# A change to a kernel

A Trainium2 kernel in raw Bass. Each change is traced through the code before it is run; then its result is given, and at the end why.

## The inputs

From the reference program:

~~~python
D_MODEL = 1024
BATCH = 1
SEQ = 256
DEPTH = 1
MEM_LEN = 256
D_CONV = D_MODEL
CONV_KERNEL = 31
D_SHORT = D_MODEL
SHORT_KERNEL = 3
D_POOL = D_MODEL
POOL_WINDOWS = (2, 4, 8, 16)
N_POOL_GROUPS = 4
POOL_GROUP = D_POOL // N_POOL_GROUPS
N_BRANCHES = 3
D_IN_PROJ = 2 * D_CONV + 3 * D_SHORT + D_POOL + N_BRANCHES * D_MODEL
N_XHEADS = 4
XHEAD_DIM = D_MODEL // N_XHEADS
N_EXPERTS = 32
TOP_K = 4
D_EXPERT = D_MODEL
SWIGLU_LIMIT = 7.0
SWIGLU_ALPHA = 1.702
EXPERT_BLOCK = 128
DEEPNORM_ALPHA = float((2 * DEPTH) ** 0.25)
DEEPNORM_BETA = float((8 * DEPTH) ** -0.25)
LN_EPS = 1e-5
DEPTH_2 = 2
HEAD_DIM = 64
N_SB_HEADS = 8
N_MOBA_HEADS = 8
N_ATT_HEADS = N_SB_HEADS + N_MOBA_HEADS
ATT_W = N_ATT_HEADS * HEAD_DIM
SB_QBLOCK = 128
MOBA_BLOCK = 256
MOBA_TOPK = 3
MOBA_QBLOCK = 32
N_RET_HEADS = 4
RET_DK = D_MODEL // N_RET_HEADS
RET_DV = 2 * RET_DK
RET_QK_W = N_RET_HEADS * RET_DK
RET_V_W = N_RET_HEADS * RET_DV
RET_CHUNK = 128
D_FF = -(-8 * D_MODEL // 768) * 256
def setup_inputs(seed=0):
    out = dict(first_inputs(seed))
    for name, value in second_inputs(seed + 1).items():
        if name != "x":
            out[name + "_2"] = value
    return out
def setup_inputs(seed=0):
    import zlib
    import numpy as np
    out = dict(_drawn_inputs(seed))
    spreads = {}
    factors = {'mem_ln_g': 4.962,
     'mem_ln_b': 2.891,
     'ln_a_b': 4.214,
     'b_a_out': 3.791,
     'b_gu': 8.0,
     'b_down': 8.0,
     'ret_gn_2': 2.883}
    for name, (base, spread) in spreads.items():
        noise = np.random.default_rng([zlib.crc32(name.encode()), seed]).standard_normal(out[name].shape)
        drawn = base * np.exp(spread * noise) if base else spread * noise
        out[name] = __import__('jax').numpy.asarray(drawn.astype(out[name].dtype))
    for name, factor in factors.items():
        out[name] = (out[name] * factor).astype(out[name].dtype)
    return out
~~~

## The kernel

This version passes the check below. Parts that the changes do not touch are left out, as marked.

~~~python
from contextlib import ExitStack
import concourse.bass as bass
import numpy as np
from concourse import mybir
F32 = mybir.dt.float32
F32R = mybir.dt.float32r
I32 = mybir.dt.int32
U32 = mybir.dt.uint32
ALU = mybir.AluOpType
ACT = mybir.ActivationFunctionType
AX_X = mybir.AxisListType.X
P = 128
D = 1024
T = 256
DC = D // P
TT = T // P
# ... lines 17 to 21 left out
BANKS = 4
TAPS_A, TAPS_B = 31, 3
# ... lines 24 to 26 left out
NEXP, TOPK = 32, 4
CAP = 64
# ... lines 29 to 32 left out
LN_EPS, RMS_EPS, GN_EPS = 1e-5, 1e-6, 1e-5
# ... lines 34 to 42 stand in the diff
PARAMS = [("b_in", 72), ("conv_a_w", TAPS_A * DC), ("conv_b_w", TAPS_B * DC), ("mem_ln_g", DC), ("mem_ln_b", DC),
          ("conv_a_b", DC), ("ln_a_g", DC), ("ln_a_b", DC), ("b_a_out", DC), ("pool_scale", DC), ("ln1_g", DC),
          ("ln1_b", DC), ("ln2_g", DC), ("ln2_b", DC), ("c_2", DC),
          ("norm_gains_2", 4 * DC), ("ret_gn_2", 16), ("ada_b_2", 96), ("b_gu", NEXP * 16)]
# ... lines 47 to 66 left out
        self.freed = []
# ... lines 68 to 71 left out
class Plan:
    def __init__(self):
        self.tiles = []
        self.units = []
# ... lines 76 to 97 left out
        b.units = []
# ... lines 99 to 126 left out
    def turn(self):
        b = Block()
        b.groups = [self.groups + q for q in range(4)]
        self.groups += 4
        for g in b.groups:
            self.products += 1
            self.done[g] = self.products
        return b
def build_program(nc, a, consts1, consts2, decay, params, rows, out):
    with ExitStack() as ctx:
        def sb(name, shape, dt=F32):
            return ctx.enter_context(nc.sbuf_tensor(name, shape, dt))
        sems = {}
        def sem(name):
            if name not in sems:
                sems[name] = ctx.enter_context(nc.semaphore(name))
            return sems[name]
        bank = [ctx.enter_context(nc.psum_tensor(f"bank{i}", [P, 512], F32)) for i in range(4)]
        pair = [ctx.enter_context(nc.psum_tensor(f"pair{i}", [P, 1024], F32)) for i in range(2)]
# ... lines 146 to 167 left out
        ones_at = sb("ones_at", [P, 32 + ADA_SUMS - 1])
# ... lines 169 to 178 left out
        def split_big(i, chunks=DC, at=0):
# ... lines 180 to 185 left out
        ident = k1("ident")
# ... lines 187 to 207 left out
        ada = []
        def ada_tiles(n):
# ... lines 210 to 219 stand in the diff
            branch_gate[name, i] = plan.block([(w_in, O_G + off + 512 * i, 512)])
# ... lines 221 to 229 left out
        pool_tile.freed = [("mm_done", plan.products)]
# ... lines 231 to 263 left out
        N1, PRODUCTS1, UNITS1 = len(plan.tiles), plan.products, len(plan.units)
        plan.shift = 2
        qkv_w, ret_w = a["att_w_qkv_2"][0], a["ret_w_in_2"][0]
        turn_h = [plan.turn()]
        aq, ak, av = [], [], []
# ... lines 269 to 277 stand in the diff
        ak.append(plan.block([(qkv_w, D + 512, 512)]))
        a_outs = plan_groups(1)
        rope_groups = plan_groups(2)
        a_outs += plan_groups(1)
# ... lines 282 to 288 stand in the diff
        gate_up, down = [], []
        def plan_feed_forward(layer):
            w = a["ffn_w_gate_up_2"][layer]
            turn_h.append(plan.turn())
# ... lines 293 to 319 left out
        evac = [sem(f"evacuated{i}") for i in range(BANKS)]
# ... lines 321 to 389 left out
        h_tok, acc = tokens(8), tokens(2)
# ... lines 391 to 395 left out
        actT = cut(e0 + 3584, 512).rearrange("p (c j) -> p c j", c=DC)
        last_actT = cut(e0, 512).rearrange("p (c j) -> p c j", c=DC)
        y_s, GT = cut(e0 + 4096, 512), cut(e0 + 4608, 256)
# ... lines 399 to 402 left out
        gateT = cut(r0 + 512, 256)
        bdown = cv_pad[:, :, :].rearrange("p c t -> p (c t)")[:, RH * T:RH * T + D]
# ... lines 405 to 415 left out
        nrounds = sb("nrounds", [P, 2], I32)
# ... lines 417 to 427 left out
        stats = small[:, 0:24].rearrange("p (i b s) -> p i b s", i=TT, b=2)
        moments = small[:, 24:28].rearrange("p (i m) -> p i m", i=TT)
        inv, warm = small[:, 30:32], small[:, 63:64]
        NSB = 8
        attn2, q2, kk2 = big(1), big(3), big(4)
# ... lines 433 to 444 left out
        rot_t = [cut(DC * T + 1024 * i, 1024).rearrange("p (h t) -> p h t", h=RH) for i in range(2)]
# ... lines 446 to 452 stand in the diff
        def ada_cols(s):
            n = len(ADA_SETS[s])
            return ada_bank[s][:, 0:4 * n].rearrange("p (q i) -> p q i", q=4)
        def mod_cols(s):
            i = ADA_SETS[s]
# ... lines 458 to 471 left out
        def split(name, src, high, low, turned=False):
# ... lines 473 to 488 left out
        s_h = [split("h0", big(6), x_high[:, :, :], x_low[:, :, :], True)]
# ... lines 490 to 495 left out
        def units_of(*blocks):
            return [u.n for b in blocks for u in b.units]
# ... lines 498 to 517 left out
        t_h = [Turn(turn_h[k], x_tok, scol(k), mcol(k // 2, 3 * (k % 2)), big(6), inv_diag) for k in range(4)]
# ... lines 519 to 635 left out
        def _(pe):
            def open_group(g):
                if g >= BANKS:
                    pe.wait_ge(evac[g % BANKS], g // BANKS)
                return bank[g % BANKS]
# ... lines 641 to 645 left out
            def feature(b, x, units=(0, 1, 2, 3, 4, 5), turned=None):
                for u in [b.units[i] for i in units if i < len(b.units)]:
                    g = b.groups[u.j]
                    acc_bank = open_group(g) if u.k0 == 0 else bank[g % BANKS]
                    pe.wait_ge(sem("w_low" if u.n else "first_low"), u.n + 1)
                    high, low = high_part(u), low_part(u)
                    if turned and u is b.units[0]:
                        first, pieces = splits[turned][0:2]
                        m = list(TURNED).index(turned)
                        for ch in range(2):
                            for k in range(u.kc):
                                if ch == 0 and k == 0:
                                    pe.wait_ge(sem("x_high"), first + 2)
                                if ch == 0:
                                    pe.wait_ge(sem(("turned_high_a", "turned_high_v")[k // 4]), 4 * m + k % 4 + 1)
                                for n, w in enumerate((high, low)):
                                    pe.matmul(acc_bank[:, ch * T:(ch + 1) * T], w[:, k, ch * P:(ch + 1) * P], x[0][:, k, :],
                                              start=k + n + ch == 0, stop=False, skip_group_check=True)
                        for k in range(u.kc):
                            if k % 4 == 0:
                                pe.wait_ge(sem("x_split"), first + 3 + k // 4)
                            for ch in range(2):
                                mm = pe.matmul(acc_bank[:, ch * T:(ch + 1) * T], high[:, k, ch * P:(ch + 1) * P],
                                               x[1][:, k, :], start=False, stop=k == b.kc - 1, skip_group_check=True)
                        mm.then_inc(sem("mm_done"), 1)
                        continue
                    for ch in range(2):
                        for k in range(u.kc):
                            kk = u.k0 + k
                            if u.n == 0 and ch == 0 and k == 4:
                                pe.wait_ge(sem("w_low"), 1)
                            if ch == 0 and u.j == 0 and kk == b.kc // 2 and x[2]:
                                pe.wait_ge(sem("x_split"), x[2])
                            for n, (w, xs) in enumerate(((high, x[0]), (high, x[1]), (low, x[0]))):
                                mm = pe.matmul(acc_bank[:, ch * T:(ch + 1) * T], w[:, k, ch * P:(ch + 1) * P],
                                               xs[:, kk, :], start=kk + ch + n == 0, stop=kk == b.kc - 1 and n == 2,
                                               skip_group_check=True)
                    mm.then_inc(sem("mm_done"), 1)
            def token(b, x, ready=None, units=(0, 1, 2, 3, 4, 5)):
# ... lines 685 to 688 left out
                for u, i in steps:
# ... lines 690 to 694 left out
                    for k in range(u.kc):
# ... lines 696 to 698 left out
                        if i == 0 and ready is not None:
                            name, before, chunks = ready
                            pe.wait_ge(sem(name), before + kk // chunks + 1)
# ... lines 702 to 705 left out
            def turn(t, between=None):
                for i in range(TT):
                    if i and between:
                        between()
                    pe.wait_ge(sem("tok_ready"), TT * t.n + i + 1)
                    for h in range(2):
                        turned = open_group(t.block.groups[2 * i + h])
                        for k in range(4):
                            c = 4 * h + k
                            x, dst = t.src[:, i, c * P:(c + 1) * P], turned[:, k * P:(k + 1) * P]
                            if t.scale:
                                mm = pe.matmul(dst, x, t.scale[i], start=True, stop=True)
                            else:
                                mm = pe.transpose(dst, x, ident)
                        mm.then_inc(sem("mm_done"), 1)
# ... lines 721 to 725 left out
            def norm_mean(n):
                for c in range(DC):
                    mm = pe.matmul(bank[4][:, 0:T], n.mean[:, :], n.src[:, c, :], start=c == 0, stop=c == DC - 1)
                mm.then_inc(sem("ln_mean"), 1)
            def norm_var(n):
                for c in range(DC):
                    if c % (DC // 2) == 0:
# ... lines 733 to 754 stand in the diff
                pe.wait_ge(sem("ada_taken"), s + 1)
                for q in range(4):
                    mm = pe.matmul(ada_cols(s)[:, q, :], ada_acc[:, q * P:(q + 1) * P], rows4[:, 0:len(ADA_SETS[s])],
                                   start=True, stop=True)
                mm.then_inc(sem("ada_reduced"), 1)
# ... lines 760 to 883 left out
            pe.matmul(bank[2][:, 0:NEXP], ones[:, :], mask[:, 1, :], start=False, stop=True).then_inc(sem("r_totals"), 1)
# ... lines 885 to 911 left out
            def turn_halves(it):
                for b in range(2):
                    pe.wait_ge(sem("m_gus"), it * 2 + (b + 1))
                    fours = gu_s[b].rearrange("p (m j) -> p j m", j=4)
                    for c in range(4):
                        mm = pe.transpose(bank[2 + b][:, c * P:(c + 1) * P], fours[:, c, :], ident)
                    mm.then_inc(sem("m_guturn"), 1)
            def turn_gates(e, dst=bank[5]):
                pe.wait_ge(sem("m_gsel"), e + 1)
# ... lines 921 to 927 stand in the diff
                    pe.wait_ge(sem("m_act"), e * 2 + (1 + t))
# ... lines 929 to 935 stand in the diff
                s, loads_in = place(e, t)
                pe.wait_ge(sem("m_act"), e * 2 + (1 + t))
                for j in range(4):
                    if j == 0:
                        pe.wait_ge(held_loaded[s], (loads_in + 1) * 16)
                    elif t and j == 2:
# ... lines 942 to 957 stand in the diff
                pe.wait_ge(sem("m_acc"), it * 4)
# ... lines 959 to 961 left out
# ... lines 962 to 971 stand in the diff
            expert_gate_up(0, range(RING))
            ada_reduce(0)
            pe.wait_ge(sem("r_gates"), 1)
            for i in range(TT):
                mm = pe.matmul(bank[5][0:NEXP, i * P:(i + 1) * P], gates[:, i, :], ident, start=True, stop=True)
# ... lines 977 to 982 left out
# ... lines 983 to 989 stand in the diff
# ... lines 990 to 992 left out
                scatter(e)
# ... lines 994 to 997 left out
# ... lines 998 to 1024 stand in the diff
                wait_evac(pe, aq[0].groups[p // 2])
                wait_evac(pe, ak[0].groups[p // 2])
# ... lines 1027 to 1088 left out
            def soft_out(m):
# ... lines 1090 to 1093 left out
                dst = open_group(g) if m % 2 == 0 else bank[g % BANKS]
# ... lines 1095 to 1097 left out
                                    soft_t[m % 2][:, j, :])
# ... lines 1099 to 1111 stand in the diff
            sb_scores(3)
            token(av[0], s_h[0], units=(1,))
            feature(aq[1], s_h[0], units=(0,))
# ... lines 1115 to 1125 left out
            feature(ak[1], s_h[0], units=(1,))
            sb_out(2)
            sb_out(3)
            token(av[1], s_h[0], units=(0,))
# ... lines 1130 to 1150 stand in the diff
                token(b, s_attn2)
            def feed_forward(layer):
                turn(t_h[2 * layer + 1])
                for i, b in enumerate(gate_up[layer]):
                    feature(b, s_h[2 * layer + 1], turned=None if i else ("h1", "h3")[layer])
# ... lines 1156 to 1184 left out
            def ret_turned(h):
                pe.wait_ge(sem("gn_x"), h + 1)
                for q, g in enumerate(ret_turn[h]):
                    dst = open_group(g)
                    for ch in range(2):
                        for i in range(TT):
                            f = RV * h + P * (2 * q + ch)
# ... lines 1192 to 1200 stand in the diff
            token(rv[2], s_h[2])
            ret_out(0)
            token(rv[3], s_h[2], units=(0,))
            ret_out(1)
            token(rv[3], s_h[2], units=(1,))
# ... lines 1206 to 1219 left out
        def _(act):
            steps = [0]
            def link(ins):
                steps[0] += 1
                ins.then_inc(sem("act_step"), 1)
                act.wait_ge(sem("act_step"), steps[0])
            highs = [0]
            def high_until(n):
                while highs[0] <= n:
# ... lines 1229 to 1232 left out
                    nc.scalar.activation(high_part(u), raw_part(u), ACT.Copy).then_inc(sem("w_high"), 1)
                    highs[0] += 1
            def split_high(name, turned=None, which=None):
                first, pieces, src, high, _ = splits[name]
                if first:
                    act.wait_ge(sem("x_split"), first)
                for k in which or range(pieces):
                    if turned:
                        wait_evac(act, turned.groups[k])
                    nc.scalar.activation(piece(high, k, pieces), piece(src, k, pieces), ACT.Copy).then_inc(sem("x_high"), 1)
# ... lines 1243 to 1246 left out
            def group(g, op):
# ... lines 1248 to 1250 left out
                ins.then_inc(evac[g % BANKS], 1)
# ... lines 1252 to 1255 left out
            def root(i, eps_col):
                stds[0] += 1
                act.wait_ge(sem("spread"), i + 1 + spreads[0])
                nc.scalar.activation(inv[:, i:i + 1], moments[:, i, 1:2], ACT.Sqrt,
                                     bias=eps[:, eps_col:eps_col + 1]).then_inc(sem("std"), 1)
                spreads[0] += 2 * i
            spreads, adds = [0], [0]
            def sum_squares(i, o=None):
                adds[0] += 1
                act.wait_ge(sem("resid"), adds[0])
                if o is None:
                    link(nc.scalar.activation(junk, x_tok[:, i, :], ACT.Square, accum_out=sums[:, 2 + i:3 + i]))
                    return
                link(nc.scalar.activation(junk[:, 0:512], x_tok[:, i, 512 * o:512 * (o + 1)], ACT.Square,
                                          accum_out=sums[:, 2 * o + i:2 * o + i + 1]))
                if o == 0:
                    link(nc.scalar.activation(sums[:, i:i + 1], sums[:, i:i + 1], ACT.Identity, scale=1.0 / D,
                                              bias=eps[:, 1:2]))
            def rms_root(i, whole=False):
                stds[0] += 1
                nc.scalar.activation(inv[:, i:i + 1], sums[:, 2 + i:3 + i], ACT.Sqrt, scale=1.0 / D,
                                     bias=eps[:, 1:2] if whole else sums[:, i:i + 1]).then_inc(sem("std"), 1)
            def ready_roots():
                nc.scalar.activation(warm, eps[:, 0:1], ACT.Sqrt)
            def turn_out(t, i):
# ... lines 1281 to 1284 left out
                ins.then_inc(evac[g % BANKS], 1)
# ... lines 1286 to 1292 left out
            def turn_out_last(t, name):
# ... lines 1294 to 1302 left out
                ins.then_inc(evac[g % BANKS], 1)
# ... lines 1304 to 1308 left out
            def gate_row_in(n):
                for o in range(2):
                    act.wait_ge(sem("gate_mm"), 2 * n + o + 1)
                    nc.scalar.activation(gate_row[:, 512 * o:512 * (o + 1)], bank[gate_banks[n][o]][:, :],
                                         ACT.Copy).then_inc(sem("gate_row"), 1)
# ... lines 1314 to 1325 left out
            def norm_square(n, blocks=None):
                if n.c:
                    act.wait_ge(sem("ln_cen"), n.c)
                for i, c in enumerate(halves(n.src)):
                    if blocks:
                        wait_evac_all(act, blocks[i:i + 1])
                    nc.scalar.activation(n.sq[:, c, :], n.src[:, c, :], ACT.Square).then_inc(sem("ln_sq"), 1)
            def norm_std(n):
                act.wait_ge(sem("ln_var"), n.n)
                if n.n > 1:
# ... lines 1336 to 1342 stand in the diff
                if s:
                    act.wait_ge(sem("ada_reduced"), s)
                nc.scalar.activation(ada_acc, ada_bank[s][:, :], ACT.Copy).then_inc(sem("ada_taken"), 1)
            act.wait_ge(sem("consts_set"), 3)
            nc.scalar.activation(warm, eps[:, 0:1], ACT.Copy)
            first = plan.units[0]
            for k in range(2):
# ... lines 1350 to 1352 left out
                nc.scalar.activation(high_part(first)[:, 4 * k:4 * k + 4, :], raw_part(first)[:, 4 * k:4 * k + 4, :],
                                     ACT.Copy).then_inc(sem("w_high" if k else "first_high"), 1)
# ... lines 1355 to 1452 left out
            def x_in(h):
                act.wait_ge(sem("x_out"), h + 1)
                nc.scalar.activation(attn[:, 2 * h:2 * h + 2, :].rearrange("p c t -> p (c t)"), bank[h][:, :],
                                     ACT.Copy).then_inc(sem("x_oT"), 1)
# ... lines 1457 to 1484 left out
            def rows_in(it):
                act.wait_ge(sem("m_gather"), it + 1)
                nc.scalar.activation(xg_s, bank[4][:, :], ACT.Copy).then_inc(sem("m_xg"), 1)
            def inputs_in(it):
                act.wait_ge(sem("m_xturn"), it + 1)
                nc.scalar.activation(xgT.rearrange("p h c j -> p c h j"),
                                     bank[6][:, :].rearrange("p (c h j) -> p c h j", c=4, h=2),
                                     ACT.Copy).then_inc(sem("m_xgT"), 1)
            def halves_in(it):
                act.wait_ge(sem("tiles_taken"), taken(it, RING - 1) + 1)
                for b in range(2):
                    nc.scalar.activation(gu_s[b], bank[b][:, :], ACT.Copy).then_inc(sem("m_gus"), 1)
# ... lines 1497 to 1501 left out
                                         ACT.Sigmoid, scale=SWISH).then_inc(sem("m_sig"), 1)
# ... lines 1503 to 1511 stand in the diff
            act.wait_ge(sem("r_gateT"), 1)
            nc.scalar.activation(gateT[0:NEXP, :], bank[5][0:NEXP, 0:T], ACT.Copy).then_inc(sem("r_gateT_in"), 1)
# ... lines 1514 to 1519 left out
            with act.Fori(0, rest) as e:
# ... lines 1521 to 1523 left out
                gates_in(e)
# ... lines 1525 to 1547 stand in the diff
                turn_rms(t_h[2 * layer + 1], ("h1", "h3")[layer])
                for i, b in enumerate(gate_up[layer]):
# ... lines 1550 to 1554 left out
                    nc.scalar.activation(ff_s[i % 2], bank[g % BANKS][:, :], ACT.Silu).then_inc(evac[g % BANKS], 1)
# ... lines 1556 to 1558 left out
            def sb_copy(p):
                act.wait_ge(sem("a_z"), p + 1)
                nc.scalar.activation(a_z[p], heads2[p % 2], ACT.Copy, scale=HD ** -0.5).then_inc(sem("a_zs"), 1)
# ... lines 1562 to 1570 left out
            def sb_in(k):
                act.wait_ge(sem("a_o"), 2 * k + 2)
                nc.scalar.activation(attn2[:, 2 * k:2 * k + 2, :].rearrange("p c t -> p (c t)"),
                                     bank[a_outs[k] % BANKS][:, :], ACT.Copy).then_inc(evac[a_outs[k] % BANKS], 1)
# ... lines 1575 to 1583 left out
            def soft_turned(m):
# ... lines 1585 to 1587 left out
                nc.scalar.activation(soft_t[m % 2], heads2[1], ACT.Copy).then_inc(sem("b_pT"), 1)
            def soft_in(k):
                act.wait_ge(sem("b_o"), 2 * k + 2)
# ... lines 1591 to 1597 stand in the diff
            sb_copy(1)
# ... lines 1599 to 1625 left out
                wait_evac(act, g)
# ... lines 1627 to 1635 stand in the diff
            soft_in(1)
            for g in b_outs:
                wait_evac(act, g)
            split_high("attn2", which=(1,))
            high_until(units_of(ao[0])[1])
            first_squares(ao)
# ... lines 1642 to 1644 left out
            high_until(units_of(rq[0])[1])
# ... lines 1646 to 1652 stand in the diff
                                     bias=eps[:, 2:3]).then_inc(sem("gn_std"), 1)
# ... lines 1654 to 1659 left out
            def ret_silu(h, j):
                g, c = rg[h].groups[j], 4 * h + 2 * j
                complete(g)
                nc.scalar.activation(ret_g[:, c:c + 2, :].rearrange("p c t -> p (c t)"), bank[g % BANKS][:, :],
                                     ACT.Silu).then_inc(evac[g % BANKS], 1)
            def ret_high(h):
                act.wait_ge(sem("ret_gated"), h + 1)
                nc.scalar.activation(ret_split[0][:, 4 * h:4 * h + 4, :], ret_g[:, 4 * h:4 * h + 4, :],
                                     ACT.Copy).then_inc(sem("ret_high"), 1)
# ... lines 1669 to 1703 left out
        def _(dve):
            steps = [0]
            def link(ins):
                steps[0] += 1
                ins.then_inc(sem("dve_step"), 1)
                dve.wait_ge(sem("dve_step"), steps[0])
            V = nc.vector
            lows = [0]
            def low_until(n):
                while lows[0] <= n:
                    u = plan.units[lows[0]]
                    dve.wait_ge(sem("w_high"), u.n + 1)
                    V.tensor_tensor(low_part(u), raw_part(u), high_part(u).bitcast(F32), ALU.subtract).then_inc(sem("w_low"), 1)
                    lows[0] += 1
            def split_low(name, which=None):
                first, pieces, src, high, low = splits[name]
                for k in which or range(pieces):
                    dve.wait_ge(sem("x_high"), first + k + 1)
                    V.tensor_tensor(piece(low, k, pieces), piece(src, k, pieces), piece(high, k, pieces).bitcast(F32),
                                    ALU.subtract).then_inc(sem("x_split"), 1)
# ... lines 1724 to 1730 left out
            def norm_finish(n, affine=True):
# ... lines 1732 to 1734 left out
                for i, half_chunks in enumerate(halves(mid)):
                    src, m = n.src[:, half_chunks, :], mid[:, half_chunks, :]
# ... lines 1737 to 1747 left out
            def conv_until(n):
                while taps[0] < n:
                    m = taps[0]
                    pair, tap, c = m // (2 * TAPS_A), m % (2 * TAPS_A) // 2, 2 * (m // (2 * TAPS_A)) + m % 2
# ... lines 1752 to 1774 left out
            def measure(i, b, src):
                V.bn_stats(stats[:, i, b, :], src[:, i, 512 * b:512 * (b + 1)]).then_inc(sem("measured"), 1)
                measures[0] += 1
            measures = [0]
            spreads, inverses = [0], [0]
            def spread(i):
                dve.wait_ge(sem("measured"), measures[0])
# ... lines 1782 to 1792 left out
            def scale_diag(t, i):
                invert(i)
                V.tensor_scalar(t.scale[i], ident, inv[:, i:i + 1], None, ALU.mult).then_inc(sem("tok_ready"), 1)
# ... lines 1796 to 1801 left out
            def turn_out_last(t, name):
                g, parts = turned_part(t, 1, 1)
                dve.wait_ge(sem("mm_done"), plan.done[g])
                first, _, src, high, low = splits[name]
# ... lines 1806 to 1850 left out
            V.memset(ones_at[:, ADA_SUMS - 1:ADA_SUMS], 1.0).then_inc(sem("ones_at"), 1)
# ... lines 1852 to 2104 left out
            for q in range(4):
                i, f = q // 2, slice((q % 2) * 512, (q % 2 + 1) * 512)
                V.tensor_scalar(acc[:, i, f], h_tok[:, i, f], ALPHA, None, ALU.mult).then_inc(sem("m_acc"), 1)
            dve.wait_ge(sem("m_acc"), 4)
# ... lines 2109 to 2113 left out
                ins.then_inc(sem("m_gsel"), 1)
# ... lines 2115 to 2135 left out
            def accumulate(e):
                for q in range(4):
                    dve.wait_ge(sem("m_scatter"), e * 4 + (q + 1))
                    i, f = q // 2, slice((q % 2) * 512, (q % 2 + 1) * 512)
                    V.tensor_tensor(acc[:, i, f], acc[:, i, f], bank[4 + q][:, :], ALU.add).then_inc(sem("m_acc"), 1)
                dve.wait_ge(sem("m_acc"), e * 4 + 8)
# ... lines 2142 to 2144 left out
            with dve.Fori(0, rest) as e:
# ... lines 2146 to 2148 left out
                activate(e + 1, 0)
# ... lines 2150 to 2185 stand in the diff
                    dve.wait_ge(sem("x_split"), splits[name][0] + splits[name][1])
                if n:
                    dve.wait_ge(sem("gate_mm"), 2 * n)
                for c in range(DC):
                    ins = V.tensor_scalar(gate_diag[:, c * P:(c + 1) * P], ident, mcol(layer, j)(c), None, ALU.mult)
# ... lines 2191 to 2203 left out
            def ada_in(s):
# ... lines 2205 to 2216 stand in the diff
                        dve.wait_ge(loaded[t.slot], t.loaded)
                        if m >= 4:
                            dve.wait_ge(sem("ada_row"), m // 4)
                        V.tensor_scalar(dst, w, c, None, ALU.mult).then_inc(sem("ada_sum"), 1)
                    else:
                        dve.wait_ge(sem("ada_sum"), ada_steps[0])
                        V.scalar_tensor_tensor(out=dst, in0=w, scalar=c, in1=dst, op0=ALU.mult,
                                               op1=ALU.add).then_inc(sem("ada_sum"), 1)
# ... lines 2225 to 2240 left out
            def rope(n):
                X, c, g = (q2, kk2)[n // 2], 4 + 2 * (n % 2), rope_groups[n]
                dve.wait_ge(sem("rope_mm"), n + 1)
                V.tensor_tensor(half(rope_t), half(bank[g % BANKS][:, :]), bcast(k2("rope_sin", T), 2),
                                ALU.mult).then_inc(evac[g % BANKS], 1)
# ... lines 2246 to 2260 left out
            def soft_scale(m):
# ... lines 2262 to 2264 left out
                for i in range(2):
                    s = soft[k][:, :, P * i:P + 2 * P * i]
                    r = bsum[k][:, 2 * i:2 * i + 2].rearrange("p (h o) -> p h o", o=1).to_broadcast([P, 2, P + P * i])
# ... lines 2268 to 2274 stand in the diff
            sb_abs(1)
# ... lines 2276 to 2302 left out
            soft_mask(3)
# ... lines 2304 to 2314 stand in the diff
                        low_until(max(plan.unit_of[g], ahead(g) - o))
# ... lines 2316 to 2318 left out
                        V.tensor_tensor(k, bank[g % BANKS][:, :], gate_row[:, 512 * o:512 * (o + 1)],
                                        ALU.mult).then_inc(evac[g % BANKS], 1)
# ... lines 2321 to 2337 left out
            def feed_forward(layer):
                low_until(units_of(gate_up[layer][0])[1])
                gate_diags(2 * layer + 1, layer, 5, ("h1", "h3")[layer])
                for i, b in enumerate(gate_up[layer]):
# ... lines 2342 to 2347 left out
                    V.tensor_tensor(ff_h[i % 2], bank[g % BANKS][:, :], ff_s[i % 2],
                                    ALU.mult).then_inc(evac[g % BANKS], 1)
# ... lines 2350 to 2380 left out
            for n_, (X, blocks) in enumerate(((q2, rq), (kk2, rk))):
# ... lines 2382 to 2390 left out
                link(V.tensor_tensor(x1, x1, rot_t[0], ALU.subtract))
# ... lines 2392 to 2399 stand in the diff
                dve.wait_ge(sem("ret_omm"), h + 1)
                for i in range(TT):
                    ins = V.bn_stats(gn_stats[:, h, i, :], bank[4 + 2 * (h % 2) + i][:, :])
# ... lines 2403 to 2422 left out
            for h in range(RH):
                low_until(units_of(rg[h + 1] if h + 1 < RH else ro[0])[1])
                for q, g in enumerate(ret_turn[h]):
# ... lines 2426 to 2432 left out
                    ins.then_inc(evac[g % BANKS], 1)
# ... lines 2434 to 2451 left out
                G.memset(gateT[rows, :], 0.0).then_inc(sem("rest_zero"), 1)
# ... lines 2453 to 2513 left out
~~~

## The check

Each version is built for the chip and then run in the instruction-level simulator with its race detector on. The run must end, and the outputs must be finite and agree with the reference within bounds. A version can fail by a data race, a semaphore race, a deadlock, NaN or inf, wrong values, a read of memory that it has not written, or a refusal by the build. The simulator fills memory that was never written with NaN and refuses most reads of bytes that still belong to an earlier tile. The race detector takes semaphore waits and drains, with what follows from them, as order. Queue order serves between TensorE's matmuls and transposes, except in the row-tile case below; on another engine it does not order a compute instruction's write after an earlier compute instruction's read, whatever the distance. It also counts as data races, when nothing orders them, two engines on one PSUM bank and 32-partition quadrant, reads included; two matmuls from different row tiles of one tiling mode into one bank and quadrant; and two Pool instructions in which different Q7 cores both read or both write the same 16 partitions, the cores being counted from each operand's start partition. A wait on an engine's compute instruction covers its earlier compute instructions. Most reads of SBUF or PSUM bytes last written under another tensor's name are refused, padding included.

## Change 1, to the kernel above

~~~diff
--- before.py
+++ after.py
@@ -34,9 +34,9 @@
 NEG = -1e30
 FF = 2816
 FC = FF // P
-BIAS = (2, 3, 5, 6)
-ADA_SETS = (range(0, 12), range(12, 14), range(14, 16), range(16, 24))
-ADA_SUMS = len(ADA_SETS[3])
+BIAS_ROUND = 1
+ADA_SETS = (range(0, 12), range(12, 16), range(16, 24))
+ADA_SUMS = len(ADA_SETS[2])
 ADA_WIDTH = 12
 HD = 64
 RH, RV = 4, 512
@@ -210,10 +210,10 @@
             for _ in range(n):
                 i = len(ada)
                 t = plan.tile([(a["ada_w_2"][i // 12][:, (i % 12) * 512:(i % 12) * 512 + 512], 0, DC)])
-                if i < ADA_SETS[3].start:
+                if i < ADA_SETS[2].start:
                     t.freed = [("ada_product", i + 1)]
                 else:
-                    t.freed = [("ada_sum", DC * (i - ADA_SETS[3].start + 1))]
+                    t.freed = [("ada_sum", DC * (i - ADA_SETS[2].start + 1))]
                 ada.append(t)
         branch_gate, branch_out = {}, {}
         def plan_gate(name, off, i):
@@ -269,9 +269,7 @@
         def plan_groups(n):
             plan.groups += n
             return [plan.groups - n + k for k in range(n)]
-        ada_tiles(1)
         aq.append(plan.block([(qkv_w, 0, 512)]))
-        ada_tiles(1)
         ak.append(plan.block([(qkv_w, D, 512)]))
         av.append(plan.block([(qkv_w, 2 * D, 512)], token=True))
         aq.append(plan.block([(qkv_w, 512, 512)]))
@@ -282,7 +280,7 @@
         av.append(plan.block([(qkv_w, 2 * D + 512, 512)], token=True))
         rope_groups += plan_groups(2)
         plan.stop()
-        ada_tiles(len(ADA_SETS[2]))
+        ada_tiles(len(ADA_SETS[1]))
         ada_group = plan_groups(1)[0]
         b_outs = plan_groups(2)
         ao = [plan.block([(a["att_w_o_2"][0], 512 * i, 512)], token=True, by_half=i == 1) for i in range(2)]
@@ -446,7 +444,7 @@
         gn_stats = rstd[:, 0:48].rearrange("p (h i s) -> p h i s", h=RH, i=TT)
         gn_moments = rstd[:, 48:64].rearrange("p (h i m) -> p h i m", h=RH, i=TT)
         gn_inv, gn_shift = (rstd[:, 64 + 8 * k:72 + 8 * k].rearrange("p (h i) -> p h i", h=RH) for k in range(2))
-        ada_bank = (bank[7], bank[5], bank[ada_group % BANKS], bank[6])
+        ada_bank = (bank[7], bank[ada_group % BANKS], bank[6])
         beside = spare[:, :, :].rearrange("p j n -> p (j n)")
         ada_sums = beside[:, 0:2 * D].rearrange("p (s n) -> p s n", s=4)
         gate_banks = ((4, 6), (4, 5), (4, 5), (4, 5))
@@ -733,22 +731,23 @@
                         pe.wait_ge(sem("ln_sq"), 2 * n.n - 1 + c // (DC // 2))
                     mm = pe.matmul(bank[5][:, 0:T], n.mean[:, :], n.sq[:, c, :], start=c == 0, stop=c == DC - 1)
                 mm.then_inc(sem("ln_var"), 1)
-            def ada_product(i):
+            def ada_product(i, chunks=range(DC)):
                 s = [i in members for members in ADA_SETS].index(True)
                 j, last = i - ADA_SETS[s].start, i == ADA_SETS[s].stop - 1
                 arrived(ada[i])
-                for k in range(DC):
+                for k in chunks:
                     o, at_col = 32 * (k % 4), 32 * k + ADA_WIDTH - 1 - j
                     mm = pe.matmul(ada_bank[s][o:o + 32, :], silu_c[:, at_col:at_col + 32], at(ada[i])[:, k, :],
                                    start=j == 0 and k < 4, stop=last and k >= 4, skip_group_check=True)
-                mm.then_inc(sem("ada_product"), 1)
+                if chunks[-1] == DC - 1:
+                    mm.then_inc(sem("ada_product"), 1)
             def ada_rows(h):
                 last = h == ADA_SUMS // 4 - 1
                 pe.wait_ge(sem("ones_at"), 1)
                 pe.wait_ge(sem("ada_sum"), 4 * DC * (h + 1))
                 for q in range(4):
                     at_col = ADA_SUMS - 1 - (4 * h + q)
-                    mm = pe.matmul(ada_bank[3][32 * q:32 * q + 32, :], ones_at[:, at_col:at_col + 32], ada_sums[:, q, :],
+                    mm = pe.matmul(ada_bank[2][32 * q:32 * q + 32, :], ones_at[:, at_col:at_col + 32], ada_sums[:, q, :],
                                    start=h == 0, stop=last, skip_group_check=True)
                 mm.then_inc(sem("ada_row"), 1)
             def ada_reduce(s):
@@ -921,7 +920,7 @@
                 for i in range(TT):
                     mm = pe.transpose(dst[:, i * P:(i + 1) * P], Gsel[i], ident)
                 mm.then_inc(sem("m_gturn"), 1)
-            def down_proj(e, tiles=(0, 1)):
+            def down_proj(e, tiles=(0, 1), dst=bank[7]):
                 for t in tiles:
                     b_in, loads_in = place(e, RING + t)
                     pe.wait_ge(held_loaded[b_in], loads_in * 16)
@@ -929,7 +928,7 @@
                     for j in range(4):
                         k = 4 * t + j
                         for o in range(2):
-                            mm = pe.matmul(bank[7][64 * o:64 * o + 64, :], actT[:, k, :],
+                            mm = pe.matmul(dst[64 * o:64 * o + 64, :], actT[:, k, :],
                                            down_held[b_in][:, j, 512 * o:512 * o + 512], start=k == 0, stop=k == DC - 1)
                     mm.then_inc(sem("tiles_taken"), 1)
             def down_last(e, t):
@@ -942,16 +941,27 @@
                         pe.wait_ge(sem("last_rows"), 16)
                     k = 4 * t + j
                     for o in range(2):
-                        mm = pe.matmul(bank[1][64 * o:64 * o + 64, :], last_actT[:, k, :],
+                        mm = pe.matmul(bank[2][64 * o:64 * o + 64, :], last_actT[:, k, :],
                                        down_held[s][:, j, 512 * o:512 * o + 512], start=k == 0, stop=k == DC - 1)
                 mm.then_inc(sem("tiles_taken"), 1)
-            def scatter(e):
+            def begin_sums(q):
+                i, f = q // 2, slice((q % 2) * 512, (q % 2 + 1) * 512)
+                pe.matmul(bank[4 + q][:, :], ident, acc[:, i, f], start=True, stop=False, skip_group_check=True)
+            def bias_rows(q):
+                pe.matmul(bank[4 + q][:, :], gateT[:, (q // 2) * P:(q // 2 + 1) * P],
+                          bdown[:, (q % 2) * 512:(q % 2 + 1) * 512], start=True, stop=False)
+            def scatter(e, begun=False, stop=True):
                 pe.wait_ge(sem("m_ys"), e + 1)
                 pe.wait_ge(sem("m_gt"), e + 1)
+                biased = isinstance(e, int) and e == BIAS_ROUND
+                if biased:
+                    pe.wait_ge(sem("rest_zero"), 2)
                 for q in range(4):
                     i, o = q // 2, 64 * (q % 2)
-                    pe.matmul(bank[4 + q][:, :], GT[o:o + 64, i * P:(i + 1) * P], y_s[o:o + 64, :], start=True,
-                              stop=True).then_inc(sem("m_scatter"), 1)
+                    if biased:
+                        bias_rows(q)
+                    pe.matmul(bank[4 + q][:, :], GT[o:o + 64, i * P:(i + 1) * P], y_s[o:o + 64, :],
+                              start=not (begun or biased), stop=stop, skip_group_check=begun).then_inc(sem("m_scatter"), 1)
             def take_expert(it):
                 pe.wait_ge(sem("m_xgT"), it + 1)
                 expert_gate_up(it, (0, 1))
@@ -962,10 +972,6 @@
             def finish_expert(e):
                 turn_gates(e)
                 down_proj(e)
-            def bias_rows(q):
-                pe.matmul(bank[BIAS[q]][:, :], gateT[:, (q // 2) * P:(q // 2 + 1) * P],
-                          bdown[:, (q % 2) * 512:(q % 2 + 1) * 512], start=True,
-                          stop=True).then_inc(sem("r_bias"), 1)
             gather(0, True)
             turn_inputs(0)
             pe.wait_ge(sem("m_xgT"), 1)
@@ -983,7 +989,6 @@
             pe.wait_ge(sem("m_acc"), 4)
             pe.wait_ge(sem("mod_ready"), 1)
             pe.wait_ge(sem("rounds_ready"), 1)
-            n = pe.value_load(nrounds[0:1, 0:1], min_val=1, max_val=T // CAP)
             rest = pe.value_load(nrounds[0:1, 1:2], min_val=NEXP - 2, max_val=T // CAP * NEXP - 2)
             def round_of(e):
                 take_expert(e + 1)
@@ -998,27 +1003,23 @@
             pe.wait_ge(sem("m_xgT"), rest + 2)
             expert_gate_up(rest + 1, (0, 1))
             pe.wait_ge(sem("m_acc"), rest * 4 + 4)
-            pe.wait_ge(sem("rest_zero"), 2)
             for q in range(4):
-                bias_rows(q)
+                begin_sums(q)
             expert_gate_up(rest + 1, (2, 3))
-            pe.wait_ge(sem("b_acc"), 4)
-            turn_gates(rest)
-            down_proj(rest, (0,))
+            pe.wait_ge(sem("m_gus"), rest * 2 + 4)
+            turn_gates(rest, bank[1])
+            down_proj(rest, (0,), bank[0])
             turn_halves(rest + 1)
-            down_proj(rest, (1,))
-            turn_gates(rest + 1, bank[0])
+            down_proj(rest, (1,), bank[0])
             down_last(rest + 1, 0)
-            scatter(rest)
+            scatter(rest, True, False)
+            turn_gates(rest + 1, bank[1])
             down_last(rest + 1, 1)
-            pe.wait_ge(sem("m_acc"), rest * 4 + 8)
-            scatter(rest + 1)
+            scatter(rest + 1, True)
             def causal_out(dst, v_cols, probs, n_rows=P):
                 pe.matmul(dst[:, 0:T], v_cols(0), probs[:, 0:T], start=True, stop=False)
                 return pe.matmul(dst[:, P:T], v_cols(1), probs[:, T:T + P], start=False, stop=True)
-            pe.wait_ge(sem("m_acc"), rest * 4 + 10)
-            ada_product(12)
-            turn(t_h[0], lambda: ada_product(13))
+            turn(t_h[0])
             def head_rows(j):
                 return slice(HD * j, HD * j + HD)
             def sb_scores(p):
@@ -1099,13 +1100,9 @@
                 mm.then_inc(sem("b_o"), 1)
             feature(aq[0], s_h[0], turned="h0")
             gate_rows(0)
-            feature(ak[0], s_h[0], units=(0,))
-            ada_reduce(1)
-            feature(ak[0], s_h[0], units=(1,))
-            pe.wait_ge(sem("m_acc"), n * (4 * NEXP) + 4)
+            feature(ak[0], s_h[0])
             pe.wait_ge(sem("gate_row"), 2)
             sb_scores(0)
-            pe.wait_ge(sem("ada_in"), 1)
             sb_scores(1)
             token(av[0], s_h[0], units=(0,))
             sb_scores(2)
@@ -1130,21 +1127,27 @@
             rope_swap(2)
             rope_swap(3)
             token(av[1], s_h[0], units=(1,))
+            first_chunks, last_chunks = range(0, DC // 2), range(DC // 2, DC)
             soft_scores(0)
+            open_group(ada_group)
+            ada_product(12, first_chunks)
             soft_scores(1)
+            ada_product(12, last_chunks)
             soft_scores(2)
-            open_group(ada_group)
-            ada_product(14)
+            ada_product(13)
             soft_turn(0)
+            ada_product(14, first_chunks)
             soft_out(0)
             soft_scores(3)
-            ada_product(15)
+            ada_product(14, last_chunks)
             soft_turn(1)
+            ada_product(15, first_chunks)
             soft_out(1)
-            ada_reduce(2)
+            ada_product(15, last_chunks)
             soft_turn(2)
             soft_out(2)
             soft_turn(3)
+            ada_reduce(1)
             soft_out(3)
             split_ready("attn2")
             for b in ao:
@@ -1192,9 +1195,9 @@
                             mm = pe.transpose(dst[:, ch * T + i * P:ch * T + (i + 1) * P], ret_x[:, i, f:f + P], ident)
                     mm.then_inc(sem("mm_done"), 1)
             token(rv[0], s_h[2])
-            ada_reduce(3)
+            ada_reduce(2)
             token(rv[1], s_h[2])
-            pe.wait_ge(sem("ada_in"), 2)
+            pe.wait_ge(sem("ada_in"), 1)
             pe.wait_ge(sem("ret_rot"), 2)
             for h in range(RH):
                 ret_scores(h)
@@ -1336,7 +1339,7 @@
                     act.wait_ge(sem("ln_out"), 2 * (n.n - 1))
                 nc.scalar.activation(rstd[:, :], bank[5][:, 0:T], ACT.Sqrt, scale=1.0 / D, bias=n.eps).then_inc(sem("ln_std"), 1)
             def ada_take(s):
-                if s == 3:
+                if s == 2:
                     act.wait_ge(sem("ada_row"), ADA_SUMS // 4)
                 else:
                     act.wait_ge(sem("ada_product"), ADA_SETS[s].stop)
@@ -1503,9 +1506,9 @@
             def gates_in(e, src=bank[5]):
                 act.wait_ge(sem("m_gturn"), e + 1)
                 nc.scalar.activation(GT, src[:, 0:T], ACT.Copy).then_inc(sem("m_gt"), 1)
-            def outputs_in(e):
+            def outputs_in(e, src=bank[7]):
                 act.wait_ge(sem("tiles_taken"), taken(e, RING + 1) + 1)
-                nc.scalar.activation(y_s, bank[7][:, :], ACT.Copy).then_inc(sem("m_ys"), 1)
+                nc.scalar.activation(y_s, src[:, :], ACT.Copy).then_inc(sem("m_ys"), 1)
             ada_take(0)
             rows_in(0)
             inputs_in(0)
@@ -1525,23 +1528,23 @@
                 outputs_in(e)
                 sigmoids(e + 1)
             halves_in(rest + 1)
-            gates_in(rest)
+            gates_in(rest, bank[1])
             sigmoids(rest + 1)
-            outputs_in(rest)
+            outputs_in(rest, bank[0])
             ready_roots()
             act.wait_ge(sem("m_scatter"), rest * 4 + 4)
-            gates_in(rest + 1, bank[0])
+            gates_in(rest + 1, bank[1])
             act.wait_ge(sem("tiles_taken"), taken(rest, RING + 1) + 3)
-            nc.scalar.activation(y_s, bank[1][:, :], ACT.Copy).then_inc(sem("m_ys"), 1)
+            nc.scalar.activation(y_s, bank[2][:, :], ACT.Copy).then_inc(sem("m_ys"), 1)
             root(0, 0)
             sum_squares(0)
             rms_root(0, True)
+            root(1, 0)
             high_until(units_of(aq[0])[0])
-            root(1, 0)
+            sum_squares(1)
+            rms_root(1, True)
             turn_out(t_h[0], 0)
             split_high("h0", t_h[0].block, (0, 1))
-            sum_squares(1)
-            rms_root(1, True)
             turn_out_last(t_h[0], "h0")
             high_until(units_of(aq[0])[1])
             def feed_forward(layer):
@@ -1591,7 +1594,6 @@
                 nc.scalar.activation(attn2[:, 4 + 2 * k:6 + 2 * k, :].rearrange("p c t -> p (c t)"),
                                      bank[b_outs[k] % BANKS][:, :], ACT.Copy).then_inc(evac[b_outs[k] % BANKS], 1)
             copy_features(aq[:1], q2)
-            ada_take(1)
             gate_row_in(0)
             copy_features(ak[:1], kk2)
             sb_copy(0)
@@ -1627,9 +1629,9 @@
             split_high("attn2", which=(0,))
             soft_exp(2)
             soft_turned(1)
-            ada_take(2)
             soft_exp(3)
             soft_turned(2)
+            ada_take(1)
             soft_in(0)
             soft_turned(3)
             high_until(units_of(ao[0])[0])
@@ -1646,7 +1648,7 @@
             turn_rms(t_h[2], "h2")
             copy_features(rq, q2)
             copy_features(rk, kk2)
-            ada_take(3)
+            ada_take(2)
             def gn_root(h):
                 act.wait_ge(sem("gn_spread"), h + 1)
                 nc.scalar.activation(gn_inv[:, h, :], gn_moments[:, h, :, 1], ACT.Sqrt,
@@ -2150,36 +2152,31 @@
                 activate(e + 1, 1)
                 accumulate(e)
             select_gated(rest)
-            for q in range(4):
-                dve.wait_ge(sem("r_bias"), q + 1)
-                i, f = q // 2, slice((q % 2) * 512, (q % 2 + 1) * 512)
-                V.tensor_tensor(acc[:, i, f], acc[:, i, f], bank[BIAS[q]][:, :], ALU.add).then_inc(sem("b_acc"), 1)
-            dve.wait_ge(sem("b_acc"), 4)
             dve.wait_ge(sem("m_gturn"), rest + 1)
             select_gated(rest + 1)
             activate(rest + 1, 0, last_actT)
             activate(rest + 1, 1, last_actT)
-            accumulate(rest)
             dve.wait_ge(sem("rows_in"), 48)
             dve.wait_ge(sem("mod_ready"), 1)
             g3, b3 = rows_3[:, 0:D], rows_3[:, D:2 * D]
-            for i in range(TT):
+            def measure_sums(i):
                 for o in range(2):
-                    q = 2 * i + o
-                    dve.wait_ge(sem("m_scatter"), rest * 4 + (q + 5))
-                    f = slice(o * 512, (o + 1) * 512)
-                    V.tensor_tensor(acc[:, i, f], acc[:, i, f], bank[4 + q][:, :], ALU.add).then_inc(sem("m_acc"), 1)
-                    dve.wait_ge(sem("m_acc"), rest * 4 + (q + 9))
-                    measure(i, o, acc)
-                    if q == 2:
-                        scale_diag(t_h[0], 0)
+                    dve.wait_ge(sem("m_scatter"), rest * 4 + (2 * i + o + 5))
+                    V.bn_stats(stats[:, i, o, :], bank[4 + 2 * i + o][:, :]).then_inc(sem("measured"), 1)
+                    measures[0] += 1
                 spread(i)
                 dve.wait_ge(sem("spread"), spreads[0])
-                link(V.scalar_tensor_tensor(out=acc[:, i, :], in0=acc[:, i, :], scalar=moments[:, i, 0:1], in1=g3,
+                link(V.scalar_tensor_tensor(out=acc[:, i, :], in0=pair[i][:, :], scalar=moments[:, i, 0:1], in1=g3,
                                             op0=ALU.subtract, op1=ALU.mult))
+            def finish_rows(i):
                 invert(i)
                 V.scalar_tensor_tensor(out=x_tok[:, i, :], in0=acc[:, i, :], scalar=inv[:, i:i + 1], in1=b3,
                                        op0=ALU.mult, op1=ALU.add).then_inc(sem("resid"), 1)
+            measure_sums(0)
+            finish_rows(0)
+            measure_sums(1)
+            scale_diag(t_h[0], 0)
+            finish_rows(1)
             turn_out(t_h[0], 0)
             def gate_diags(n, layer, j, name):
                 if name:
@@ -2205,12 +2202,12 @@
                 dve.wait_ge(sem("ada_reduced"), s + 1)
                 m, bias = mod_cols(s)
                 V.tensor_tensor(m, ada_cols(s), bias, ALU.add).then_inc(
-                    evac[ada_group % BANKS] if s == 2 else sem("ada_in"), 1)
+                    evac[ada_group % BANKS] if s == 1 else sem("ada_in"), 1)
             ada_steps = [0]
             def ada_sum(n):
                 for _ in range(n):
                     m, k = ada_steps[0] // DC, ada_steps[0] % DC
-                    t = ada[ADA_SETS[3].start + m]
+                    t = ada[ADA_SETS[2].start + m]
                     dst, w = ada_sums[:, m % 4, :], at(t)[:, k, :]
                     c = silu_c[:, 32 * k + ADA_WIDTH - 1:32 * k + ADA_WIDTH]
                     if k == 0:
@@ -2268,7 +2265,6 @@
                     ins = V.tensor_tensor(s, s, r, ALU.mult)
                 ins.then_inc(sem("b_prob"), 1)
             low_until(units_of(av[0])[0])
-            ada_in(1)
             dve.wait_ge(sem("c2_in"), 32)
             low_until(units_of(av[0])[1])
             sb_abs(0)
@@ -2304,11 +2300,11 @@
             soft_scale(2)
             split_low("attn2", (0,))
             soft_scale(3)
-            ada_in(2)
+            low_until(units_of(ao[0])[0])
+            split_low("attn2", (1,))
+            ada_in(1)
             wait_evac(dve, ada_group)
             scales(2)
-            low_until(units_of(ao[0])[0])
-            split_low("attn2", (1,))
             def add_gated(n, blocks, then, last=False):
                 for o, b in enumerate(blocks):
                     for i, g in enumerate(b.groups):
@@ -2392,8 +2388,8 @@
                 V.tensor_tensor(x2, x2, rot_t[1], ALU.add).then_inc(sem("ret_rot"), 1)
                 dve.wait_ge(sem("ret_rot"), n_ + 1)
             low_until(units_of(rv[2])[1])
-            ada_in(3)
-            dve.wait_ge(sem("ada_in"), 2)
+            ada_in(2)
+            dve.wait_ge(sem("ada_in"), 1)
             scales(3)
             gate_diags(2, 1, 2, None)
             def gn_measure(h):
~~~

### Trace

1. The hunks in order.
- Constants: `BIAS` becomes `BIAS_ROUND = 1`; `ADA_SETS` goes from four sets to three (0-11, 12-15, 16-23); `ADA_SUMS` stays 8.
- `ada_tiles`, `ada_sum`, `ada_take` and `ada_rows` are re-indexed; tiles 12 and 13 move from around `aq[0]` to after `plan.stop()`.
- `ada_bank` becomes banks 7, `ada_group % BANKS`, 6.
- `ada_product` takes `chunks`; `down_proj` takes `dst`; `down_last` writes bank 2.
- `begin_sums` puts `acc` into banks 4-7 by identity; `bias_rows` moves into `scatter(1)`.
- The PE tail uses banks 0, 1 and 2; waits on `b_acc`, on late `m_acc` values and on the first `ada_in` go, as does `n`.
- ACT changes sources and the root order.
- DVE drops the bias sums and last two accumulates, and reads `pair[i]`.
- `ada_in` and `split_low` are reordered.

2. `begin_sums` reads `acc` and opens banks 4-7. The last loop trip, e = rest-1, ends with `dve.wait_ge(sem("m_acc"), e * 4 + 8)`, which is rest\*4+4, exactly what PE waits for. So `acc` is complete and DVE has read banks 4-7. ACT's read of bank 5 is ordered by `m_gt` and that of bank 7 by `m_ys`, both in `scatter(rest-1)`. Bank 6's read by `inputs_in` is ordered by `m_xgT` rest+2. Bank 4's read by `rows_in` precedes that same increment on ACT. No reader remains.

3. Does anything clear bits or overwrite banks 4-7 before the sums end? The PE tail is `expert_gate_up` (banks 0 and 1), `turn_gates` to bank 1, `down_proj` to bank 0, `turn_halves` (banks 2 and 3), `down_last` to bank 2. None touches 4-7. The flags are start=True in `begin_sums`, False/False in `scatter(rest)`, False/True in `scatter(rest+1)`, all over 512 columns and 128 partitions. The Trainium skill's PSUM page says a matmul without `first_mm` adds where the bit is set, so acc + e(rest) + e(rest+1) results.

4. Row tiles: bank 4+q gets K=128 from the identity, then K=64 at partition 64\*(q%2) in both scatters. The two K=64 products in one bank share a row tile (q=0: 0 and 0; q=1: 64 and 64). The K=128 product is another tiling mode, so the stated conflict of different row tiles of one mode is absent. The same holds for `bias_rows`.

5. Bank 1 and bank 0 in the tail. `expert_gate_up(rest+1)` fills them; `halves_in(rest + 1)` reads them and raises `m_gus` to 2(rest+1)+2 = rest\*2+4. PE waits for that value before `turn_gates(rest, bank[1])`, so the write follows the read. The second `turn_gates(rest + 1, bank[1])` follows `scatter(rest)`, whose `m_gt` wait rest+1 is ACT's read of bank 1. Bank 0's read by `outputs_in(rest, bank[0])` precedes `m_ys` rest+1.

6. Bank 2 in `down_last`: who still reads it? `turn_halves(rest+1)` put half 0 there, read by `activate(rest + 1, 0, ...)`. `down_last(.,0)` waits `m_act` 2(rest+1)+1. If `activate(.,1)` read bank 2 as well, this would be a race. That body is left out. Each bank holds 128\*512 values, that is 1024 gate/up columns for 64 rows, just enough for the 4 chunks of one `actT` half. The printed layout points to bank 2+t per t, but does not settle it.

7. `tiles_taken` order: `down_proj` 0, `down_proj` 1, `down_last` 0, `down_last` 1, as before. ACT waits +1 for bank 0 and +3 for bank 2; the counts agree. GT's second write waits `m_scatter` rest\*4+4, the four increments of `scatter(rest)`. `y_s` comes later on ACT still.

8. Bias: `isinstance(e, int) and e == BIAS_ROUND` needs a round 1 emitted with a Python int. Would a loop register make the bias vanish? The PE loop lines after `scatter(e)` are left out. `round_of` is a function, which suits peeled rounds followed by a loop; ACT and DVE inline their bodies. Nothing printed shows that it is not peeled. DVE's `accumulate(1)` adds bias and rows together, once.

9. Bias operands at round 1: `gateT` rows 0-31 are written by ACT before its loop, so `m_gt` 2 covers them; the other rows have `rest_zero` 2. The load of `bdown` has no printed wait, before or after; its ordering is in left-out lines. It is read some 30 rounds earlier now, so this is a real exposure. Group flags are True/False, then False/True, a proper pair.

10. DVE tail. `measure_sums(i)` waits `m_scatter` rest\*4+2i+o+5; `scatter(rest+1)` gives +5..+8 for q=0..3. For i=0, o=0 DVE reads bank 4 while PE may write banks 5-7: other banks. `in0=pair[i][:, :]` is the only PSUM tensor input; `g3` is in SBUF. It writes `acc`, which PE read before those increments. The link waits before `finish_rows` reads `acc`.

11. Root counts: ACT gives `std` in the order root 0, rms 0, root 1, rms 1. DVE inverts in the order finish 0, scale 0, finish 1, scale 1 (the last unprinted but kept). The sequence matches. `root(1, 0)` waits the `spread` from `measure_sums(1)`, which needs no ACT after `rms_root(0)`. `sum_squares(1)` waits `resid` 2, after `invert(1)` on the `std` of `root(1, 0)`, already issued. No cycle. `rms_root(0)` rewrites inv only after `resid` 1, behind the DVE read.

12. Removed `m_acc` waits: `sb_scores` and `gate_rows(0)` need banks 4-7 free. `turn(t_h[0])` waits this turn's second `tok_ready`, from a DVE instruction after `finish_rows(1)` and so after both `pair` reads. The tail also leaves banks 0-2 read: `m_ys` and `m_gt` rest+2 are awaited in `scatter(rest+1)`; bank 3 is covered by `m_act` in `down_last(.,1)`.

13. Ada set 1: j runs 0..3. Tile 12's first half k=0..3 starts all four quadrants; tile 15's k=4..7 stops them. `ada_product` increments only with the chunk ending at 7, reaching 13..16. `ada_take(1)` waits 16 and `ada_reduced` 1. `ada_reduce(1)` waits `ada_taken` 2; `ada_in(1)` waits `ada_reduced` 2 and gives the group's one evac increment. `ada_in` now only gets set 2's increment, and both waits ask for 1.

14. Deadlock over the new order? PE: `ada_product(15, last_chunks)`, turn 2, out 2, turn 3, `ada_reduce(1)`, out 3. ACT: `soft_turned(2)`, `ada_take(1)`, `soft_in(0)`, `soft_turned(3)`. Each ACT wait is met by PE work ahead of `ada_reduce(1)`. DVE's `split_low("attn2", (1,))` needs `soft_in(1)`, hence out 3, which needs no later DVE step. The ao group sharing the ada bank waits for `ada_in(1)`, which follows that split; fine.

15. `open_group(ada_group)` moves ahead of `soft_scores(1)`. The bank's previous group is ada_group-4, probably the first of `av[1]`, whose product precedes. Its evacuation lines are left out; a cycle would need it to sit behind the work on `soft_scores(1)`, and nothing printed says so.

16. No certain fault stands. The riskiest new access is the accumulated banks 4-7 read through `pair[i]`, closed by the `m_scatter` waits. What remains open is in left-out lines: round peeling, the `bdown` load, and the half read by `activate`. The forecast is that the version passes.

Verdict before the run: it passes the check (chance of passing: 74 in 100).

### Result

The version passed the check. It also gave the right result on a Trainium2 chip.

## Why change 1 passed

A near version failed with a data race:

~~~text
PsumBankConflict: PSUM bank conflict (core 0): PE WRITE(bank1) and the earlier Activation READ(bank1) both use PSUM bank 1, partitions 0-31, and nothing orders them: the earlier instruction is Activation instruction #463 and engine PE is only synchronized with Activation instructions through #462.
Prior Instruction I-10572 : ACT Activation wait:S[m_gturn]>=R[Activation_tmp_10562] out=[dt.float32@arena_set+10752:[[18432, 128], [1, 256]]] in=[dt.float32@bank1_set:[[512, 128], [1, 256]], 0, 1, 0] func=ActivationFunctionType.Copy  update:S[m_gt]++1
[cut]
~~~

From that version to this one:

~~~diff
--- before.py
+++ after.py
@@ -1012,7 +1012,7 @@
             turn_halves(rest + 1)
             down_proj(rest, (1,), bank[0])
-            turn_gates(rest + 1, bank[1][:, T:2 * T])
             down_last(rest + 1, 0)
             scatter(rest, True, False)
+            turn_gates(rest + 1, bank[1])
             down_last(rest + 1, 1)
             scatter(rest + 1, True)
@@ -1534,5 +1534,5 @@
             ready_roots()
             act.wait_ge(sem("m_scatter"), rest * 4 + 4)
-            gates_in(rest + 1, bank[1][:, T:2 * T])
+            gates_in(rest + 1, bank[1])
             act.wait_ge(sem("tiles_taken"), taken(rest, RING + 1) + 3)
             nc.scalar.activation(y_s, bank[2][:, :], ACT.Copy).then_inc(sem("m_ys"), 1)
~~~

The place most easily broken is bank 1 in the PE tail. `turn_gates(rest, bank[1])` fills it, ACT's `gates_in(rest, bank[1])` reads its first 256 columns and raises `m_gt` to rest+1, and PE then writes the bank again for round rest+1. In this version that write stands after `scatter(rest, True, False)`, which holds `pe.wait_ge(sem("m_gt"), e + 1)` with e = rest: PE has seen the read finish.

The near version issued `turn_gates(rest + 1, bank[1][:, T:2 * T])` before `scatter(rest, True, False)`, aimed at the other 256 columns. Its message names an ACT Copy from `bank1_set`, 256 columns, `update:S[m_gt]++1`, #463, with PE synchronized only through #462. The reader is likely `gates_in(rest, bank[1])`, and #462 likely the last copy of `halves_in(rest + 1)`, which PE awaits through `m_gus`. The message does not print the PE instruction; the moved transpose is the likely one.

The deciding rule, in the check, the message and the Trainium skill's PSUM page, is that two engines on one bank and 32-partition quadrant conflict unless something orders them; the page adds that disjoint columns conflict as well. By that page the near version would be a hazard on the chip (not run).

The trace in hindsight. The forecast was right. Step 5 decided it: the second `turn_gates` "follows `scatter(rest)`, whose `m_gt` wait rest+1 is ACT's read of bank 1", the very order the near version lacked. Step 16 ranked the `pair[i]` reads as riskier, a ranking no run tests.

Recounted: rest\*4+4, rest\*2+4, `std` order, and `ada_product` 13 to 16 agree with the printed code; so does ada_group-4 as the first group of `av[1]`, if a block has two groups (the body of `block` is left out).

Steps 6, 8, 9, 11, 12 and 15 rested partly on left-out lines. For the run made, the pass settles the bank 2 reader, the `bdown` load, bank 3 and the `ada_group` evacuation as free of reported races or hangs, and the bias as within bounds.

To carry over. When a PSUM bank is reused in a reordered tail, find the last reader on another engine and check that a wait or drain, with what follows from it, orders the writer after that read, for instance a wait on the semaphore that the reader or a later compute instruction of its engine raises; using the bank's other columns does not replace that order.
